# A change to a kernel

A Trainium2 kernel in raw Bass. Each change is traced through the code before it is run; then its result is given, and at the end why.

## The inputs

From the reference program:

~~~python
D_MODEL = 1024
BATCH = 1
SEQ = 512
DEPTH = 2
CHUNK = 64
N_EVEN = (DEPTH + 1) // 2
N_ODD = DEPTH // 2
LRU_WIDTH = 512
LRU_BLOCKS = 8
LRU_BLOCK = LRU_WIDTH // LRU_BLOCKS
LRU_CONV = 4
LRU_C = 8.0
SB_HEADS = 8
SB_HEAD_DIM = 64
SB_WIDTH = SB_HEADS * SB_HEAD_DIM
SB_QBLOCK = 128
EVEN_IN = 2 * LRU_WIDTH + 3 * SB_WIDTH
EVEN_MIX = LRU_WIDTH + SB_WIDTH
SW_HEADS = 16
SW_KV_HEADS = 4
SW_GROUPS = SW_HEADS // SW_KV_HEADS
SW_HEAD_DIM = 64
SW_WINDOW = 128
SW_WINDOW_CHUNKS = SW_WINDOW // CHUNK
ODD_IN = (SW_HEADS + 2 * SW_KV_HEADS) * SW_HEAD_DIM
ROPE_THETA = 10000.0
D_FF = 2816
FFN_CONV = 3
RMS_EPS = 1e-6
kernel_name = "hybrid_rglru_stickbreak_swa_convffn"
~~~

The reference program's inputs, by name, type and shape:

~~~text
x: float32 [1, 512, 1024]
positions: int32 [1, 512]
even_w_in: float32 [1, 1024, 2560]
even_conv_w: float32 [1, 4, 512]
even_conv_b: float32 [1, 512]
lru_w_a: float32 [1, 8, 64, 64]
lru_b_a: float32 [1, 8, 64]
lru_w_x: float32 [1, 8, 64, 64]
lru_b_x: float32 [1, 8, 64]
lru_lambda: float32 [1, 512]
even_w_out: float32 [1, 1024, 1024]
odd_w_qkv: float32 [1, 1024, 1536]
odd_sinks: float32 [1, 16]
odd_w_o: float32 [1, 1024, 1024]
ffn_w_up: float32 [2, 1024, 5632]
ffn_conv_w: float32 [2, 3, 5632]
ffn_conv_b: float32 [2, 5632]
ffn_w_down: float32 [2, 2816, 1024]
norm_mix_pre: float32 [2, 1024]
norm_mix_post: float32 [2, 1024]
norm_ffn_pre: float32 [2, 1024]
norm_ffn_post: float32 [2, 1024]
~~~

## The kernel

This version passes the check below. Parts that the changes do not touch are left out, as marked.

~~~python
from contextlib import ExitStack
import numpy as np
import concourse.bass as bass
from concourse import mybir
F32 = mybir.dt.float32
F32R = mybir.dt.float32r
BF16 = mybir.dt.bfloat16
I32 = mybir.dt.int32
ALU = mybir.AluOpType
ACT = mybir.ActivationFunctionType
AX = mybir.AxisListType
P = 128
T = 512
D = 1024
DT = D // P
TT = T // P
LRU = 512
LT = LRU // P
HD = 64
SB_HEADS = 8
PAIRS = SB_HEADS // 2
F = 2816
FT = F // P
CHUNK = 64
NCH = T // CHUNK
KV = 4
EPS = 1e-6
SCALE = HD ** -0.5
MASKED = -1e30
RING = 3
UK = 8
DOWN_K = [(0, 8), (8, 16), (16, FT)]
WIDE_K = [(0, 4), (4, 8), (8, 12), (12, 16), (16, 20), (20, FT)]
WIDE_TAIL = 4
N_IN, N_OUT, N_UP, N_DOWN, N_QKV = 10, 4, FT, 4 * len(DOWN_K), 6
U_IN = 0
U_OUT = [N_IN, 0]
U_UP = [U_OUT[0] + N_OUT, 0]
U_DOWN = [U_UP[0] + N_UP, 0]
U_QKV = U_DOWN[0] + N_DOWN
U_OUT[1] = U_QKV + N_QKV
U_UP[1] = U_OUT[1] + N_OUT
U_DOWN[1] = U_UP[1] + N_UP
N_UNITS = U_DOWN[1] + N_DOWN
G_SHIFT = N_DOWN - 4
HALF = T // 2
N_BOUNDARY = 3
V_CONV = 64
V_CONVB, V_BA, V_BX, V_LAM = V_CONV + 16, V_CONV + 20, V_CONV + 24, V_CONV + 28
V_ROWS0 = V_LAM + 4
V_ROWSF = 4 * 2 * FT
def group_of(u):
    shift = 0
    for layer in range(2):
        if u >= U_DOWN[layer] + N_DOWN:
            shift += G_SHIFT
        elif u >= U_DOWN[layer]:
            return U_DOWN[layer] - shift + (u - U_DOWN[layer]) // len(DOWN_K)
    return u - shift
G_QKV = group_of(U_QKV)
G_OUT1 = group_of(U_OUT[1])
U_V = U_QKV + 2
ROPE_UNITS = [U_QKV + j for j in (0, 1, 3, 4, 5)]
U_LAST_OUT = U_OUT[1] + 3
U_OUT_END = U_OUT[0] + N_OUT - 1
OWN_SLOT = U_UP + [U_LAST_OUT, U_OUT_END]
SW_STEPS = 2 * KV
HALVED = {U_UP[0], U_UP[0] + 1, U_QKV, U_QKV + 1, U_UP[1], U_UP[1] + 1}
def post_squares(bi):
    return 8 * bi
def post_sums(bi):
    return (0, 11, 11 + 7)[bi]
def last_square(bi, h):
    return 6 + h if bi == 1 else 4 + 3 * h
def pre_sums(p):
    return (DT - 1) * p
def a_halves(bi):
    return (0, 3, 4)[bi]
def full_tiles(bi):
    return (0, 1, 4)[bi]
def evacuated(g):
    return g + 1 - N_IN if g < G_QKV else g + 1 - N_IN - N_QKV
def dmas_of(u):
    for layer in range(2):
        if U_UP[layer] <= u < U_DOWN[layer]:
            return 2
    return 1
def slot(u):
    if u in OWN_SLOT:
        return RING + OWN_SLOT.index(u)
    return (u - sum(u > x for x in OWN_SLOT)) % RING
def slot_before(u):
    return max((v for v in range(u) if slot(v) == slot(u)), default=-1)
def loaded_at(u):
    return 16 * sum(dmas_of(v) for v in range(2, u + 1) if slot(v) == slot(u))
def build(nc, io, out):
    es = ExitStack()
    def sem(name):
        return es.enter_context(nc.semaphore(name))
    base = (nc.sbuf_base + 31) // 32 * 32
    where = [base]
    def at(name, shape, dt, offset):
        return nc.alloc_sbuf_tensor_at(name, shape, dt, offset=offset)
    def size(shape, dt):
        n = 2 if dt == BF16 else 4
        for s in shape[1:]:
            n *= s
        return (n + 31) // 32 * 32
    def begin_at(r):
        where[0] += (r - where[0]) % 512
    def place(name, shape, dt):
        t = at(name, shape, dt, where[0])
        where[0] += size(shape, dt)
        return t
    w_raw, w_lo, w_hi = [], [], []
    for s in range(RING):
        w_lo.append(at(f"w_lo{s}", [P, UK, 2, P], F32R, where[0]))
        w_raw.append(place(f"w_raw{s}", [P, UK, 2, P], F32))
        w_hi.append(place(f"w_hi{s}", [P, UK, 2, P], F32R))
    x = place("x", [P, DT, T], F32)
    m_at = where[0]
    m = at("m", [P, DT, T], F32, m_at)
    hx_hi = place("hx_hi", [P, DT, T], F32R)
    hx_lo_f32 = at("hx_lo_f32", [P, DT, T], F32, where[0])
    hx_lo = place("hx_lo", [P, DT, T], F32R)
    const = place("const", [P, 4 * P + 2], F32)
    ident, ones, tri, mask = (const[:, P * i:P * i + P] for i in range(4))
    inv_freq, rope_sign = const[:, 4 * P:4 * P + 1], const[:, 4 * P + 1:4 * P + 2]
    const_r = place("const_r", [P, 4 * P], F32R)
    tri_r, ones_r, ident_r, mask_r = (const_r[:, P * i:P * i + P] for i in range(4))
    vec = place("vec", [P, V_ROWS0 + 2 * V_ROWSF], F32)
    nlam = place("nlam", [P, LT], F32)
    plam = place("plam", [P, LT], F32)
    narrow = place("narrow", [P, 10, 8], F32)
    std = place("std", [P, TT], F32)
    rcol = place("rcol", [P, TT], F32)
    sink = place("sink", [P, 8], F32)
    nsink = place("nsink", [P, 8], F32)
    sink_row = place("sink_row", [P, 16], F32)
    rbc = place("rbc", [P, T], F32)
    tables_at = where[0]
    cos_t = place("cos_t", [P, T], F32)
    sin_t = place("sin_t", [P, T], F32)
    sumsq_at = where[0]
    sumsq = place("sumsq", [P, T], F32)
    tmp0 = where[0]
    ug = place("ug", [P, T], F32)
    uv = place("uv", [P, T], F32)
    cg = place("cg", [P, T], F32)
    cv = place("cv", [P, T], F32)
    begin_at(128)
    g0 = where[0]
    big0 = g0 + 320
    g_hi = place("g_hi", [P, FT, T], F32R)
    g_lo = place("g_lo", [P, FT, T], F32R)
    where[0] += big0 - g0
    assert where[0] <= nc.sbuf_usable_end, (where[0], nc.sbuf_usable_end)
    sq = [at(f"sq{b}", [P, T], F32, tmp0 + (0, 2, 3)[b] * T * 4) for b in range(3)]
    diag = at("diag", [P, TT, P], F32, tmp0 + T * 4)
    class big:
        at_ = big0
    def inbig(name, shape, dt):
        t = at(name, shape, dt, big.at_)
        big.at_ += size(shape, dt)
        assert big.at_ <= where[0], name
        return t
    SPAN = sum(T - P * j for j in range(TT))
    TAIL = 3 * P
    def block_at(j, q):
        return {0: 0, 1: T, 2: 2 * T}[q - j] + P * j if q - j < 3 else T + TAIL
    yb_hi = inbig("yb_hi", [P, LT, T], F32R)
    yb_lo = inbig("yb_lo", [P, LT, T], F32R)
    v0 = inbig("v0", [P, TT, LRU], F32)
    q_at = big.at_
    qT = inbig("qT", [P, LT, T], F32)
    K_AT = [big.at_, sumsq_at, tmp0 + 2 * T * 4, tmp0 + 3 * T * 4]
    kT = [inbig("kT0", [P, T], F32), sumsq] + [at(f"kT{2 + i}", [P, T], F32, tmp0 + (2 + i) * T * 4) for i in range(2)]
    sp, sp_lo, sp_hi, z_s = [], [], [], []
    for e in range(2):
        sp_lo.append(at(f"sp_lo{e}", [P, SPAN], F32R, big.at_))
        sp.append(inbig(f"sp{e}", [P, SPAN], F32))
        z_s.append(at(f"z_s{e}", [P, SPAN], F32, big.at_))
        sp_hi.append(inbig(f"sp_hi{e}", [P, SPAN], F32R))
    tail, tail_lo, tail_hi = [], [], []
    for h in range(SB_HEADS):
        p = h // 2
        here = q_at + p * T * 4 if h % 2 == 0 else K_AT[p]
        tail.append(at(f"tail{h}", [P, TAIL], F32, here))
        tail_lo.append(at(f"tail_lo{h}", [P, TAIL], F32R, here))
        tail_hi.append(at(f"tail_hi{h}", [P, TAIL], F32R, big0 + (h % 2) * LT * T * 4 + p * T * 4))
    warm = at("warm", [P, HALF], F32, big0)
    lru0 = big.at_
    xc = inbig("xc", [P, LT, T], F32)
    ya_hi = at("ya_hi", [P, LT, T], F32R, big.at_)
    lru_a = at("lru_a", [P, LT, T], F32, big.at_)
    lru_r = inbig("lru_r", [P, LT, T], F32)
    ya_lo = at("ya_lo", [P, LT, T], F32R, big.at_)
    lru_i = inbig("lru_i", [P, LT, T], F32)
    gr = at("gr", [P, LT, T], F32, big.at_)
    xc_sw = at("xc_sw", [P, LT, T], F32, big.at_)
    lru_th = inbig("lru_th", [P, LT, T], F32)
    x_in = at("x_in", [P, TT, D], F32, lru0)
    vrow = at("vrow", [P, 5, P], F32, lru0 + TT * D * 4)
    pos_i = at("pos_i", [P, T], I32, big.at_)
    assert big.at_ + T * 4 <= nc.sbuf_usable_end
    gate_w = at("gate_w", [P, 2, LT, P], F32, tables_at)
    ang, turns, angc = (at(n, [P, T], F32, big0 + (24 + i) * T * 4) for i, n in enumerate(("ang", "turns", "angc")))
    for layer in range(2):
        x_at = big0 + (1 + layer) * DT * T * 4
        w_lo.append(at(f"w_lo_x{layer}", [P, UK, 2, P], F32R, x_at))
        w_raw.append(at(f"w_raw_x{layer}", [P, UK, 2, P], F32, x_at))
        w_hi.append(at(f"w_hi_x{layer}", [P, UK, 2, P], F32R, x_at + DT * T * 4))
    for slots, t in ((w_lo, hx_lo), (w_raw, hx_lo_f32)):
        for u in (U_LAST_OUT, U_OUT_END):
            assert OWN_SLOT.index(u) == len(slots) - RING
            slots.append(t[:, :, HALF:T].rearrange("p k (b n) -> p k b n", b=2))
    big.at_ = big0
    y_hi = inbig("y_hi", [P, DT, T], F32R)
    y_lo = inbig("y_lo", [P, DT, T], F32R)
    mix0 = big.at_
    big.at_ = mix0
    qr = inbig("qr", [P, KV, NCH, 2, CHUNK], F32)
    kk = at("kk", [P, KV, T], F32, tmp0)
    assert tmp0 + KV * T * 4 <= big0
    v1 = inbig("v1", [P, TT, KV * HD], F32)
    v1s = inbig("v1s", [P, TT, KV * HD], F32)
    rp, rsw = [], []
    for i in range(2):
        if i:
            w_hi.append(at("w_hi_o", [P, UK, 2, P], F32R, big.at_))
        rp.append([inbig(f"rp{i}{b}", [P, T], F32) for b in range(2)])
        rsw.append([inbig(f"rsw{i}{b}", [P, T], F32) for b in range(2)])
    w_hi.append(at("w_hi_e", [P, UK, 2, P], F32R, q_at))
    prob = [inbig(f"prob{b}", [P, 8, P], F32) for b in range(2)]
    probT = [inbig(f"probT{b}", [P, 8, P], F32) for b in range(2)]
    m_tok = at("m_tok", [P, TT, D], F32, m_at)
    x_tok = at("x_tok", [P, TT, D], F32, m_at + TT * D * 4)
    last_gain = at("last_gain", [P, D], F32, tables_at)
    ps = es.enter_context(nc.psum_tensor("ps", [P, 8 * T], F32))
    def bank(b, n=1):
        return ps[:, T * b:T * (b + n)]
    OUT0_BANKS = [6, 0, 4, 2]
    def wide(w):
        return w[:].rearrange("p (k a) b n -> p k (a b n)", a=2)
    def wide_bank(half, t):
        g = group_of(U_DOWN[1])
        if half == 0:
            return bank((group_banks(g), group_banks(g) + 1, 6, 7)[t])
        return bank((group_banks(g + 2), group_banks(g + 2) + 1, turn_bank(0), turn_bank(1))[t])
    def turn_bank(i):
        return group_banks(group_of(U_DOWN[1]) + 1) + i % 2
    def tokens_of(h):
        return slice(HALF * h, HALF * h + HALF)
    def halves(t):
        return t.rearrange("p (h c) -> p h c", h=2)
    def out_tile(u, b0, b):
        if u in HALVED:
            return bank(b0, 2).rearrange("p (h b c) -> p b h c", h=2, b=2)[:, b]
        return halves(bank(b0 + b))
    def group_banks(g):
        if g == G_QKV + N_QKV - 1:
            return 0
        if g >= G_OUT1:
            return (2, 0, 4)[(g - N_IN) % 3]
        if N_IN <= g < N_IN + N_OUT:
            return OUT0_BANKS[g - N_IN]
        return 2 * (g % 3) if g < N_IN else 2 * ((g - N_IN) % 3)
    def out_half_bank(u, h):
        return bank((6, 3)[h] if u == U_LAST_OUT else group_banks(group_of(u)) + h)
    S_BANKS, T_BANK, O_BANK = 4, 6, 7
    def half_bank(n):
        return n if n < 4 else 6 + n % 2
    def gate_bank(g):
        return bank(g % 3)
    SB_OUT = 3
    def sb_set(h):
        return 3 * (h % 2)
    ident_in, warm_ready = sem("ident_in"), sem("warm_ready")
    const_in, vec_in, pos_in, gates_in, sink_in = (sem(n) for n in (
        "const_in", "vec_in", "pos_in", "gates_in", "sink_in"))
    x_loaded = [sem(f"x_loaded{q}") for q in range(4)]
    first_in = [sem(f"first_in{n}") for n in range(8)]
    first_hi, first_lo, pregain_in = sem("first_hi"), sem("first_lo"), sem("pregain_in")
    w_loaded = [sem(f"w_loaded{s}") for s in range(RING + len(OWN_SLOT))]
    w_hi_done, w_lo_done, unit_done, group_evac = (sem(n) for n in (
        "w_hi_done", "w_lo_done", "unit_done", "group_evac"))
    half_mm, half_evac = sem("half_mm"), sem("half_evac")
    consts_cast, vec_mm, vec_done, xt_mm, xt_copied = (sem(n) for n in (
        "consts_cast", "vec_mm", "vec_done", "xt_mm", "xt_copied"))
    hx_hi_done, hx_ready, post_t, x_new, m_first = (sem(n) for n in (
        "hx_hi_done", "hx_ready", "post_t", "x_new", "m_first"))
    sq_done, sum_done, ms_mm, std_done, rcol_done, diag_done, bc_mm, rbc_done = (sem(n) for n in (
        "sq_done", "sum_done", "ms_mm", "std_done", "rcol_done", "diag_done", "bc_mm", "rbc_done"))
    psq_done, psum_done, pms_mm, pstd_done, prcol_done, pdiag_done, pbc_mm = (sem(n) for n in (
        "psq_done", "psum_done", "pms_mm", "pstd_done", "prcol_done", "pdiag_done", "pbc_mm"))
    ahalf_mm, ahalf_evac = sem("ahalf_mm"), sem("ahalf_evac")
    psq_last = sem("psq_last")
    setup_v, setup_a = sem("setup_v"), sem("setup_a")
    xc_swapped = sem("xc_swapped")
    xc_center, xc_tap, gate_mm, gate_act, lru_act, lru_dve = (sem(n) for n in (
        "xc_center", "xc_tap", "gate_mm", "gate_act", "lru_act", "lru_dve"))
    y_hi_done, y_ready = sem("y_hi_done"), sem("y_ready")
    ya_hi_done, ya_ready, yb_hi_done, yb_ready = (sem(n) for n in ("ya_hi_done", "ya_ready", "yb_hi_done", "yb_ready"))
    z_mm, abs_done, exp_done, ln_done, sp_done, sp_hi_done, sp_lo_done = (sem(n) for n in (
        "z_mm", "abs_done", "exp_done", "ln_done", "sp_done", "sp_hi_done", "sp_lo_done"))
    cum_mm, w_done, av_mm = (sem(n) for n in ("cum_mm", "w_done", "av_mm"))
    tail_sum, tail_done, tail_hi_done, tail_lo_done = (sem(n) for n in ("tail_sum", "tail_done", "tail_hi_done", "tail_lo_done"))
    scaled, center, tapped, gelu_done, prod_done, g_hi_done, g_ready = (sem(n) for n in (
        "scaled", "center", "tapped", "gelu_done", "prod_done", "g_hi_done", "g_ready"))
    rope_sw = [[sem(f"rope_swapped{i}{b}") for b in range(2)] for i in range(2)]
    rope_raw, rope_tables, rope_cos, rope_mul, rope_done, v_shift, v_raw = (sem(n) for n in (
        "rope_raw", "rope_tables", "rope_cos", "rope_mul", "rope_done", "v_shift", "v_raw"))
    k_copied, sinkm_done = sem("k_copied"), sem("sinkm_done")
    s_mm, smax_done, negm_done, p_done, ex_done, sw_step, pn_done, pt_mm, pt_copied, o_mm = (sem(n) for n in (
        "s_mm", "smax_done", "negm_done", "p_done", "ex_done", "sw_step", "pn_done", "pt_mm", "pt_copied", "o_mm"))
    last_gain_in, xtok_mm, xtok_copied, mtok_mm, mtok_sq, mtok_done = (sem(n) for n in (
        "last_gain_in", "xtok_mm", "xtok_copied", "mtok_mm", "mtok_sq", "mtok_done"))
    tok_sum, tok_std, tok_rms, out_done, stored = (sem(n) for n in ("tok_sum", "tok_std", "tok_rms", "out_done", "stored"))
    PHASES = [U_IN, U_OUT[0], U_UP[0], U_DOWN[0], U_QKV, U_OUT[1], U_UP[1], U_DOWN[1]]
    FFN_TAPS = V_ROWS0
    def ffn_vec(layer, what, j):
        return FFN_TAPS + V_ROWSF * layer + 2 * FT * what + j
    def gain(which, layer, i):
        c = 16 * which + 8 * layer + i
        return vec[:, c:c + 1]
    def col(c):
        return vec[:, bass.ds(c, 1)] if not isinstance(c, int) else vec[:, c:c + 1]
    def tile_(t, i):
        return t[:, bass.ds(i, 1), :].rearrange("p a t -> p (a t)") if not isinstance(i, int) else t[:, i, :]
    def sw_kw(s, c):
        return HD if s % 2 == 0 and c == 0 else P
    def by_head(t):
        return t.rearrange("p (h c) -> p h c", h=2)
    def y_tokens(t, s):
        kv, hf = s // 2, s % 2
        return t[:, 2 * kv:2 * kv + 2, HALF * hf:HALF * hf + HALF].rearrange("p g (c t) -> p g c t", t=CHUNK)
    def values_out():
        return bank(O_BANK).rearrange("p (c g t) -> p g c t", c=4, g=2)
    def split_at(layer, u):
        return {0: u + 4, 1: None, 2: None}.get(u - U_UP[layer], u + 2)
    block = es.enter_context(nc.Block())
    def first_piece(n):
        return n % 2, slice(2 * (n // 2), 2 * (n // 2) + 2)
    def piece_signal(n, early, done):
        return done if n >= 6 else early
    def piece_wait(engine, n, early, done):
        if n >= 6:
            engine.wait_ge(done, n - 5)
        else:
            engine.wait_ge(early, n + 1)
    @block.sync
    def _(sp_):
        def slot_free(u, i=None, per=0):
            if i is not None:
                sp_.wait_ge(unit_done, i * per + (u - RING + 1))
            elif slot_before(u) >= 0:
                sp_.wait_ge(unit_done, slot_before(u) + 1)
        def load(u, src, dst=None):
            s = slot(u)
            sp_.dma_start(w_raw[s][:] if dst is None else dst, src).then_inc(w_loaded[s], 16)
        def cols(w, c0, n=2 * P):
            c = slice(c0, c0 + n) if isinstance(c0, int) else bass.ds(c0, n)
            return w[:, c].rearrange("(k p) n -> p k n", p=P)
        def whole(s, k=UK):
            return w_raw[s][:, 0:k].rearrange("p k b n -> p k (b n)")
        def load_cols(u, w, c0):
            slot_free(u)
            load(u, cols(w, c0), whole(slot(u)))
        w_in, w_qkv = io["even_w_in"][0], io["odd_w_qkv"][0]
        order = [1024, 1536, 2048, 0, 256, 1280, 1792, 2304, 512, 768]
        sp_.dma_start(ident, io["consts"][:, 0:P]).then_inc(ident_in, 16)
        xv = io["x"][0].rearrange("(t p) d -> p t d", p=P)
        for q in range(4):
            sp_.dma_start(x_in[:, :, 256 * q:256 * q + 256], xv[:, :, 256 * q:256 * q + 256]).then_inc(x_loaded[q], 16)
            for n in (2 * q, 2 * q + 1):
                u, ks = first_piece(n)
                sp_.dma_start(w_raw[u][:, ks].rearrange("p k b n -> p k (b n)"),
                              cols(w_in, order[u])[:, ks]).then_inc(first_in[n], 16)
            if q == 0:
                sp_.dma_start(const[:, P:4 * P + 2], io["consts"][:, P:4 * P + 2]).then_inc(const_in, 16)
        row = 16
        rows = [(io[n].rearrange("l (i c) -> (l i) c", c=P), 16) for n in ("norm_mix_post", "norm_ffn_pre", "norm_ffn_post")]
        rows.append((io["even_conv_w"][0].rearrange("k (i c) -> (k i) c", c=P), 16))
        rows.append((io["even_conv_b"][0].rearrange("(i c) -> i c", c=P), 4))
        rows.append((io["lru_b_a"][0].rearrange("(i a) c -> i (a c)", a=2), 4))
        rows.append((io["lru_b_x"][0].rearrange("(i a) c -> i (a c)", a=2), 4))
        rows.append((io["lru_lambda"][0].rearrange("(i c) -> i c", c=P), 4))
        for src, n in rows:
            sp_.dma_start(vrow[row:row + n, 0, :], src).then_inc(vec_in, 16)
            row += n
        for layer in range(2):
            wv = io["ffn_conv_w"][layer].rearrange("k (i c) -> (k i) c", c=P)
            bv = io["ffn_conv_b"][layer].rearrange("(i c) -> i c", c=P)
            n = 2 * FT
            sp_.dma_start(vrow[0:2 * n, 1 + 2 * layer, :], wv[0:2 * n]).then_inc(vec_in, 16)
            sp_.dma_start(vrow[0:n, 2 + 2 * layer, :], wv[2 * n:3 * n]).then_inc(vec_in, 16)
            sp_.dma_start(vrow[n:2 * n, 2 + 2 * layer, :], bv).then_inc(vec_in, 16)
        load_cols(2, w_in, order[2])
        sp_.dma_start(pos_i[:], io["positions"][0:1, :].broadcast_to([P, T])).then_inc(pos_in, 16)
        sp_.dma_start(sink_row[:], io["odd_sinks"][0:1, :].broadcast_to([P, 16])).then_inc(sink_in, 16)
        for g, name in enumerate(("lru_w_a", "lru_w_x")):
            wv = io[name][0].rearrange("(i a) c d -> a c i d", a=2)
            for a in range(2):
                r = HD * (a if g == 0 else 1 - a)
                sp_.dma_start(gate_w[r:r + HD, g, :, HD * a:HD * a + HD], wv[a]).then_inc(gates_in, 16)
        for u in range(3, N_IN):
            load_cols(u, w_in, order[u])
            if u == 8:
                sp_.wait_ge(xc_tap, 3 * LT)
                for a in range(2):
                    r = HD * (1 - a)
                    sp_.dma_start(xc_sw[r:r + HD], xc[HD * a:HD * a + HD]).then_inc(xc_swapped, 16)
        for layer in range(2):
            if layer == 1:
                def swap_halves(i):
                    for b in range(2):
                        sp_.wait_ge(rope_raw, 2 * i + b + 1)
                        for a in range(4):
                            c = a ^ 1
                            sp_.dma_start(rsw[i % 2][b][32 * a:32 * a + 32, :], rp[i % 2][b][32 * c:32 * c + 32, :]).then_inc(rope_sw[i % 2][b], 16)
                for j, c0 in enumerate((D, 0, D + KV * HD, 256)):
                    load_cols(U_QKV + j, w_qkv, c0)
                swap_halves(0)
                swap_halves(1)
                load_cols(U_QKV + 4, w_qkv, 512)
                load_cols(U_QKV + 5, w_qkv, 768)
                sp_.wait_ge(rope_done, 4)
                for kv in range(KV):
                    a, b = kv % 2, 1 - kv % 2
                    sp_.dma_start(kk[HD * b:HD * b + HD, kv, :], kk[HD * a:HD * a + HD, kv, :]).then_inc(k_copied, 16)
                sp_.wait_ge(v_raw, 4)
                sp_.dma_start(v1s[0:64, 1:TT, :], v1[64:128, 0:TT - 1, :]).then_inc(v_shift, 16)
                sp_.dma_start(v1s[64:128, 1:TT, :], v1[0:64, 1:TT, :]).then_inc(v_shift, 16)
                for i in (2, 3, 4):
                    swap_halves(i)
                    load_cols(U_OUT[1] + i - 2, io["odd_w_o"][0], 256 * (i - 2))
                sp_.wait_ge(unit_done, U_QKV + N_QKV)
                load_cols(U_LAST_OUT, io["odd_w_o"][0], 768)
                sp_.wait_ge(rope_done, 12)
                sp_.dma_start(last_gain[:], io["norm_ffn_post"][1:2, :].broadcast_to([P, D])).then_inc(last_gain_in, 16)
            if layer == 0:
                for j in range(N_OUT):
                    if U_OUT[0] + j == U_OUT_END:
                        sp_.wait_ge(unit_done, N_IN)
                    load_cols(U_OUT[0] + j, io["even_w_out"][0], 256 * j)
            w_up = io["ffn_w_up"][layer]
            def load_up(u, j, i=None):
                slot_free(u, i, RING)
                for b in range(2):
                    load(u, cols(w_up, j * P + F * b, P), w_raw[slot(u)][:, :, b, :])
            if layer == 0:
                sp_.wait_ge(av_mm, PAIRS)
            else:
                sp_.wait_ge(o_mm, SW_STEPS)
            for j in range(4):
                load_up(U_UP[layer] + j, j)
            with sp_.Fori(0, 6) as i:
                for j in range(RING):
                    load_up(U_UP[layer] + 4 + j, i * RING + (4 + j), i)
            w_down = io["ffn_w_down"][layer]
            if layer == 1:
                for half in range(2):
                    for c, (k0, k1) in enumerate(WIDE_K):
                        u = U_DOWN[1] + len(WIDE_K) * half + c
                        slot_free(u)
                        src = w_down[k0 * P:k1 * P, T * half:T * half + T].rearrange("(k p) n -> p k n", p=P)
                        load(u, src, wide(w_raw[slot(u)])[:, 0:k1 - k0])
                continue
            with sp_.Fori(0, 4) as i:
                for c, (k0, k1) in enumerate(DOWN_K):
                    u = U_DOWN[layer] + c
                    slot_free(u, i, RING)
                    src = w_down[k0 * P:k1 * P, bass.ds(i * 256, 256)].rearrange("(k p) n -> p k n", p=P)
                    load(u, src, whole(slot(u), k1 - k0))
        for t in range(TT):
            for h in range(2):
                half = slice(h * D // 2, (h + 1) * D // 2)
                sp_.wait_ge(out_done, 2 * t + h + 1)
                sp_.dma_start(out[0, P * t:P * t + P, half], m_tok[:, t, half]).then_inc(stored, 16)
        sp_.wait_ge(stored, 16 * 2 * TT)
    @block.gpsimd
    def _(pool):
        def pre_norm(p):
            for i in range(1, DT):
                pool.wait_ge(sq_done, DT * p + i + 1)
                if i == 1:
                    if p:
                        pool.wait_ge(pms_mm, 2 * p)
                    ins = pool.tensor_tensor(sumsq[:], sq[0][:], sq[1][:], ALU.add)
                else:
                    pool.wait_ge(sum_done, pre_sums(p) + i - 1)
                    ins = pool.tensor_tensor(sumsq[:], sumsq[:], sq[i % 2][:], ALU.add)
                ins.then_inc(sum_done, 1)
        def whole_sums(bi, n):
            for i in range(1, n):
                pool.wait_ge(psq_done, post_squares(bi) + i + 1)
                if i == 1:
                    pool.wait_ge(ms_mm, bi + 1)
                    ins = pool.tensor_tensor(sumsq[:], sq[0][:], sq[1][:], ALU.add)
                else:
                    pool.wait_ge(psum_done, post_sums(bi) + i - 1)
                    ins = pool.tensor_tensor(sumsq[:], sumsq[:], sq[i % 3][:], ALU.add)
                ins.then_inc(psum_done, 1)
        def half_sums(bi, h):
            for j in range(2):
                q = 2 + 3 * h + j
                pool.wait_ge(psq_done, post_squares(bi) + q + 1)
                for b in range(2):
                    pool.wait_ge(psum_done, post_sums(bi) + 1 + 5 * h + 2 * j + b)
                    pool.tensor_tensor(sumsq[:, tokens_of(h)], sumsq[:, tokens_of(h)], sq[q % 3][:, tokens_of(b)], ALU.add).then_inc(psum_done, 1)
        def last_sum(bi, h):
            q = last_square(bi, h)
            pool.wait_ge(psq_done, post_squares(bi) + q + 1)
            pool.wait_ge(psum_done, post_sums(bi) + (5 + h if bi == 1 else 5 + 5 * h))
            pool.tensor_tensor(sumsq[:, tokens_of(h)], sumsq[:, tokens_of(h)], sq[q % 3][:, 0:HALF], ALU.add).then_inc(psum_done, 1)
        pre_norm(0)
        whole_sums(0, 2)
        half_sums(0, 0)
        last_sum(0, 0)
        half_sums(0, 1)
        last_sum(0, 1)
        pre_norm(1)
        whole_sums(1, 6)
        last_sum(1, 0)
        last_sum(1, 1)
        pre_norm(2)
        whole_sums(2, 2)
        half_sums(2, 0)
        last_sum(2, 0)
        half_sums(2, 1)
        last_sum(2, 1)
        pre_norm(3)
    @block.scalar
    def _(act):
        def split_hi(u, k=UK, i=None, per=RING, cnt=0):
            s = slot(u)
            at_ = loaded_at(u)
            act.wait_ge(w_loaded[s], at_ if i is None else i * cnt + at_)
            act.activation(w_hi[s][:, 0:k], w_raw[s][:, 0:k], ACT.Copy).then_inc(w_hi_done, 1)
        def square(p, i, src):
            if i >= 2:
                act.wait_ge(sum_done, pre_sums(p) + max(1, i - 2))
            elif p:
                act.wait_ge(pms_mm, 2 * p)
            act.activation(sq[i % 2][:], src, ACT.Square).then_inc(sq_done, 1)
        def root(p):
            act.wait_ge(ms_mm, p + 1)
            act.activation(std[:], bank(7)[:, 0:TT], ACT.Sqrt, scale=1.0 / D, bias=eps).then_inc(std_done, 1)
        def post_square(bi, q, src):
            if q < 3:
                act.wait_ge(ms_mm, bi + 1)
            elif bi == 1:
                act.wait_ge(psum_done, post_sums(bi) + max(1, q - 3))
            elif q == 7:
                act.wait_ge(pms_mm, 2 * bi + 1)
            else:
                act.wait_ge(psum_done, post_sums(bi) + {3: 1, 4: 1, 5: 3, 6: 5}[q])
            if q in (last_square(bi, 0), last_square(bi, 1)):
                act.activation(sq[q % 3][:, 0:HALF], src[:, 0:HALF], ACT.Square).then_inc(psq_done, 1)
                act.activation(sq[q % 3][:, HALF:T], src[:, HALF:T], ACT.Square).then_inc(psq_last, 1)
                return
            act.activation(sq[q % 3][:], src, ACT.Square).then_inc(psq_done, 1)
        def post_root(bi, h):
            act.wait_ge(pms_mm, 2 * bi + h + 1)
            act.activation(std[:, 2 * h:2 * h + 2], bank(7)[:, 2 * h:2 * h + 2], ACT.Sqrt, scale=1.0 / D, bias=eps).then_inc(pstd_done, 1)
        eps = narrow[:, 9, 0:1]
        def first_split_hi(n):
            u, ks = first_piece(n)
            act.wait_ge(first_in[n], 16)
            act.activation(w_hi[u][:, ks], w_raw[u][:, ks], ACT.Copy).then_inc(piece_signal(n, first_hi, w_hi_done), 1)
        act.dma_start(vrow[0:16, 0, :], io["norm_mix_pre"].rearrange("l (i c) -> (l i) c", c=P)).then_inc(pregain_in, 16)
        act.preload_act_table_set("sqrt_and_others")
        for i in range(2):
            first_split_hi(i)
            if i == 0:
                act.wait_ge(vec_done, 1)
            act.wait_ge(xt_mm, i + 1)
            act.activation(hx_hi[:, i, :], bank(6 + i), ACT.Identity, scale=gain(0, 0, i)).then_inc(hx_hi_done, 1)
        for i in range(2, DT):
# ... lines 580 to 593 left out
        def sines():
            act.wait_ge(setup_v, 3)
            act.activation(sin_t[:], ang[:], ACT.Sin).then_inc(setup_a, 1)
            act.activation(cos_t[:], angc[:], ACT.Sin).then_inc(setup_a, 1)
        def z_of(h):
            return bank(sb_set(h), 3)[:, 0:SPAN]
        def sb_softplus(h):
            act.wait_ge(z_mm, h // 2 + 1)
            if h >= 2:
                act.wait_ge(cum_mm, h - 1)
            t = sp[h % 2]
            act.activation(t[:], z_of(h), ACT.Abs).then_inc(abs_done, 1)
            act.wait_ge(abs_done, h + 1)
            act.activation(t[:], t[:], ACT.Exp, scale=-1.0).then_inc(exp_done, 1)
            act.wait_ge(exp_done, h + 1)
            act.activation(t[:], t[:], ACT.Ln, bias=1.0).then_inc(ln_done, 1)
        def sb_hi(h):
            act.wait_ge(sp_done, h + 1)
            if h >= 2:
                act.wait_ge(av_mm, h // 2)
            act.activation(sp_hi[h % 2][:], sp[h % 2][:], ACT.Copy).then_inc(sp_hi_done, 1)
        def sb_tail_hi(h):
            act.wait_ge(tail_done, h + 1)
            act.activation(tail_hi[h][:], tail[h][:], ACT.Copy).then_inc(tail_hi_done, 1)
        def sb_weights(h):
            act.wait_ge(cum_mm, h + 1)
            act.activation(z_s[h % 2][:], z_of(h), ACT.Exp).then_inc(w_done, 1)
        def sb_out(p):
            act.wait_ge(av_mm, p + 1)
            act.activation(yb_hi[:, p, :], bank(SB_OUT), ACT.Copy).then_inc(yb_hi_done, 1)
        def center_tap(t):
            act.wait_ge(half_evac, 6 + t + 1)
            act.activation(xc[:, t, :], (ug, uv)[t % 2][:], ACT.Identity, scale=col(V_CONV + 12 + t),
                           bias=col(V_CONVB + t)).then_inc(xc_center, 1)
        def lru_gates():
            for t in range(LT):
                for b, (dst, bias) in enumerate(((lru_r, V_BA), (lru_i, V_BX))):
                    act.wait_ge(gate_mm, 2 * t + b + 1)
                    act.activation(dst[:, t, :], gate_bank(2 * t + b), ACT.Sigmoid, bias=col(bias + t)).then_inc(gate_act, 1)
            act.wait_ge(setup_v, 2)
            act.wait_ge(gate_act, 2 * LT)
            for t in range(LT):
                act.activation(lru_th[:, t, :], lru_r[:, t, :], ACT.Tanh, scale=plam[:, t:t + 1]).then_inc(lru_act, 1)
            act.preload_act_table_set("natural_log_exp_and_others")
        def lru_decays():
            act.wait_ge(lru_act, LT)
            for t in range(LT):
                act.activation(lru_a[:, t, :], lru_r[:, t, :], ACT.Exp, scale=nlam[:, t:t + 1]).then_inc(lru_act, 1)
# ... lines 642 to 687 left out
        def whole_squares(bi, i, u):
            for b in range(2):
                if b == 0:
                    act.wait_ge(m_first, full_tiles(bi) + i + 1)
                else:
                    act.wait_ge(unit_done, u + 1)
                post_square(bi, 2 * i + b, bank(group_banks(group_of(u)) + b))
        def half_square(bi, h, j, u):
            if h == 0:
                act.wait_ge(ahalf_mm, a_halves(bi) + j + 1)
            else:
                act.wait_ge(unit_done, u + 1)
            post_square(bi, 6 + h if bi == 1 else 2 + 3 * h + j, out_half_bank(u, h))
        def half_out(bi, h, j, u):
            i = 3 if bi == 1 else 1 + j
            half_square(bi, h, j, u)
            act.activation(m[:, 2 * i:2 * i + 2, tokens_of(h)], halves(out_half_bank(u, h)),
                           ACT.Copy).then_inc(group_evac if h else ahalf_evac, 1)
        def raw(i):
            u = ROPE_UNITS[i]
            act.wait_ge(unit_done, u + 1)
            if i >= 2:
                act.wait_ge(rope_done, 2 * i)
            for b in range(2):
                act.activation(halves(rp[i % 2][b][:]), out_tile(u, group_banks(group_of(u)), b), ACT.Copy,
                               scale=SCALE if i else 1.0).then_inc(rope_raw, 1)
        def boundary(bi, which, layer, last, splits):
            def hi(h, i):
                act.wait_ge(x_new, 2 * DT * bi + DT * h + i + 1)
                act.activation(hx_hi[:, i, tokens_of(h)], x[:, i, tokens_of(h)], ACT.Identity,
                               scale=gain(which, layer, i)).then_inc(hx_hi_done, 1)
# ... lines 719 to 741 left out
        def out_projection(layer):
            u = U_OUT[layer]
            whole_squares(2 * layer, 0, u)
            split_hi(u + 4)
# ... lines 746 to 763 left out
        def token_squares(half, t):
            if half == 0 and t == TT - 1:
                act.wait_ge(unit_done, U_DOWN[1] + len(WIDE_K))
            else:
                act.wait_ge(mtok_mm, (TT - 1) * half + t + 1)
            if TT * half + t >= 2:
                act.wait_ge(mtok_sq, TT * half + t - 1)
            act.activation(sq[t % 2][:], wide_bank(half, t), ACT.Square, accum_out=narrow[:, t, half:half + 1]).then_inc(mtok_sq, 1)
# ... lines 772 to 837 left out
        def sw_copy(s, q):
            act.wait_ge(pt_mm, 2 * s + q + 1)
            if s >= 2:
                act.wait_ge(o_mm, s - 1)
            act.activation(probT[s % 2][:, 4 * q:4 * q + 4, :], bank(T_BANK).rearrange("p (e k) -> p e k", k=P),
                           ACT.Copy).then_inc(pt_copied, 1)
        def sw_out(s):
            act.wait_ge(o_mm, s + 1)
            act.activation(y_tokens(y_hi, s), values_out(), ACT.Copy).then_inc(y_hi_done, 1)
# ... lines 847 to 864 left out
    def _(dve):
        def split_lo(u, k=UK, i=None):
            s = slot(u)
            dve.wait_ge(w_hi_done, u + 1 if i is None else i * RING + (u + 1))
            dve.tensor_tensor(w_lo[s][:, 0:k], w_raw[s][:, 0:k], w_hi[s][:, 0:k], ALU.subtract).then_inc(w_lo_done, 1)
        def split_lo_part(u, k0, k1):
            s = slot(u)
            dve.wait_ge(w_hi_done, u + 1)
            ins = dve.tensor_tensor(w_lo[s][:, k0:k1], w_raw[s][:, k0:k1], w_hi[s][:, k0:k1], ALU.subtract)
            if k1 == UK:
                ins.then_inc(w_lo_done, 1)
        def inverse_rms(p):
            dve.wait_ge(std_done, p + 1)
            if p:
                dve.wait_ge(pdiag_done, 2 * p)
            dve.reciprocal(rcol[:], std[:]).then_inc(rcol_done, 1)
            dve.wait_ge(rcol_done, p + 1)
            for t in range(TT):
                ins = dve.tensor_scalar(diag[:, t, :], ident, rcol[:, t:t + 1], None, ALU.mult)
            ins.then_inc(diag_done, 1)
        def post_inverse(bi, h):
            dve.wait_ge(pstd_done, 2 * bi + h + 1)
            dve.reciprocal(rcol[:, 2 * h:2 * h + 2], std[:, 2 * h:2 * h + 2]).then_inc(prcol_done, 1)
            dve.wait_ge(prcol_done, 2 * bi + h + 1)
            for t in (2 * h, 2 * h + 1):
                ins = dve.tensor_scalar(diag[:, t, :], ident, rcol[:, t:t + 1], None, ALU.mult)
            ins.then_inc(pdiag_done, 1)
        def spread(p):
            dve.wait_ge(bc_mm, p + 1)
            dve.tensor_copy(rbc[:], bank(6 if p else 4)).then_inc(rbc_done, 1)
        dve.memset(narrow[:, 9, 0:1], EPS)
        dve.memset(warm[:], 1.0).then_inc(warm_ready, 1)
        def first_split_lo(n):
            u, ks = first_piece(n)
            piece_wait(dve, n, first_hi, w_hi_done)
            dve.tensor_tensor(w_lo[u][:, ks], w_raw[u][:, ks], w_hi[u][:, ks], ALU.subtract).then_inc(piece_signal(n, first_lo, w_lo_done), 1)
        dve.wait_ge(vec_mm, 1)
        dve.tensor_copy(vec[:, 0:16], bank(5)[:, 0:16]).then_inc(vec_done, 1)
# ... lines 903 to 936 left out
        def step(ins):
            made[0] += 1
            ins.then_inc(chain, 1)
            dve.wait_ge(chain, made[0])
# ... lines 941 to 972 left out
        def rotary_signs():
            dve.wait_ge(setup_a, 3)
            step(dve.tensor_scalar(sin_t[:], sin_t[:], rope_sign, None, ALU.mult))
            dve.wait_ge(sink_in, 16)
            v = sink_row[:].rearrange("p (k g h) -> p g k h", g=2, h=2)
            for g in range(2):
                step(dve.tensor_copy(sink[64 * g:64 * g + 64, :].rearrange("p (h k) -> p k h", h=2), v[64 * g:64 * g + 64, g]))
            step(dve.tensor_scalar(nsink[:], sink[:], -1.0, None, ALU.mult))
        def z_of(h):
            return bank(sb_set(h), 3)[:, 0:SPAN]
        def sb_softplus(h):
            dve.wait_ge(ln_done, h + 1)
            t = sp[h % 2]
            dve.scalar_tensor_tensor(out=t[:], in0=z_of(h), scalar=0.0, in1=t[:], op0=ALU.max, op1=ALU.add).then_inc(sp_done, 1)
        def sb_lo(h):
            dve.wait_ge(sp_hi_done, h + 1)
            dve.wait_ge(tail_done, h + 1)
            dve.tensor_tensor(sp_lo[h % 2][:], sp[h % 2][:], sp_hi[h % 2][:], ALU.subtract).then_inc(sp_lo_done, 1)
        def sb_tail(h):
            t = sp[h % 2]
            dve.wait_ge(sp_done, h + 1)
            dve.tensor_tensor(tail[h][:, 0:2 * P], t[:, T + P:T + TAIL], t[:, 2 * P:T], ALU.add).then_inc(tail_sum, 1)
            dve.wait_ge(tail_sum, h + 1)
            dve.tensor_tensor(tail[h][:, 2 * P:TAIL], t[:, 2 * T + P:SPAN], tail[h][:, P:2 * P], ALU.add).then_inc(tail_done, 1)
        def sb_tail_lo(h):
            dve.wait_ge(tail_hi_done, h + 1)
            dve.tensor_tensor(tail_lo[h][:], tail[h][:], tail_hi[h][:], ALU.subtract).then_inc(tail_lo_done, 1)
        def sb_out(p):
            dve.wait_ge(yb_hi_done, p + 1)
            dve.tensor_tensor(yb_lo[:, p, :], bank(SB_OUT), yb_hi[:, p, :], ALU.subtract).then_inc(yb_ready, 1)
        def half_done(n):
            if n % 2:
                dve.wait_ge(unit_done, n // 2 + 1)
            else:
                dve.wait_ge(half_mm, n // 2 + 1)
        def evac_q(n, t):
            half_done(n)
            dve.tensor_tensor(qT[:, t, :], bank(half_bank(n)), rbc[:], ALU.mult).then_inc(half_evac, 1)
        def evac_k(n, t):
            half_done(n)
            dve.scalar_tensor_tensor(out=kT[t][:], in0=bank(half_bank(n)), scalar=SCALE, in1=rbc[:],
                                     op0=ALU.mult, op1=ALU.mult).then_inc(half_evac, 1)
        def evac_v(n, c0):
            half_done(n)
            for t in (2 * (n % 2), 2 * (n % 2) + 1):
                ins = dve.tensor_scalar(v0[:, t, c0:c0 + 256], bank(half_bank(n))[:, 256 * (t % 2):256 * (t % 2) + 256], rcol[:, t:t + 1], None, ALU.mult)
            ins.then_inc(half_evac, 1)
        def evac_xr(n, t):
            half_done(n)
            if t >= 2:
                dve.wait_ge(xc_tap, 3 * (t - 1))
            dve.tensor_tensor((ug, uv)[t % 2][:], bank(half_bank(n)), rbc[:], ALU.mult).then_inc(half_evac, 1)
        def taps(t):
            dve.wait_ge(xc_center, t + 1)
            for s in range(1, 4):
                if s > 1:
                    dve.wait_ge(xc_tap, 3 * t + s - 1)
                dve.scalar_tensor_tensor(out=xc[:, t, s:], in0=(ug, uv)[t % 2][:, 0:T - s], scalar=col(V_CONV + 4 * (3 - s) + t),
                                         in1=xc[:, t, s:], op0=ALU.mult, op1=ALU.add).then_inc(xc_tap, 1)
        def evac_gr(n, t):
            half_done(n)
            dve.tensor_tensor(gr[:, t, :], bank(half_bank(n)), rbc[:], ALU.mult).then_inc(half_evac, 1)
# ... lines 1035 to 1115 left out
        def m_copy(bi, i, u):
            for b in range(2):
                dve.wait_ge(psq_done, post_squares(bi) + 2 * i + b + 1)
                ins = dve.tensor_copy(m[:, 2 * i + b, :], bank(group_banks(group_of(u)) + b))
            ins.then_inc(group_evac, 1)
        def out_projection(layer):
            u = U_OUT[layer]
            m_copy(2 * layer, 0, u)
            split_lo(u + 4)
# ... lines 1125 to 1136 left out
            def add(h, i):
                dve.wait_ge(post_t, 2 * DT * bi + DT * h + i + 1)
                dve.tensor_tensor(x[:, i, tokens_of(h)], x[:, i, tokens_of(h)], bank(6 + h)[:, HALF:T], ALU.add).then_inc(x_new, 1)
            def lo(h, i):
                dve.wait_ge(hx_hi_done, DT + 2 * DT * bi + DT * h + i + 1)
                dve.scalar_tensor_tensor(out=hx_lo[:, i, tokens_of(h)], in0=x[:, i, tokens_of(h)], scalar=gain(*pre, i),
                                         in1=hx_hi[:, i, tokens_of(h)], op0=ALU.mult, op1=ALU.subtract).then_inc(hx_ready, 1)
# ... lines 1144 to 1212 left out
        def last_down():
            n = len(WIDE_K)
            for half in range(2):
                for c in range(n):
                    v = U_DOWN[1] + n * half + c + 2
                    if v < N_UNITS:
                        k0, k1 = WIDE_K[(c + 2) % n]
                        split_lo(v, 2 * (k1 - k0))
                for t in range(TT):
                    token_gains(half, t)
# ... lines 1223 to 1269 left out
        def sink_of(t, s):
            return by_head(t[:])[:, :, s // 2:s // 2 + 1].broadcast_to([P, 2, 4])
# ... lines 1272 to 1303 left out
        def sw_lo(s):
            dve.wait_ge(y_hi_done, s + 1)
            dve.tensor_tensor(y_tokens(y_lo, s), values_out(), y_tokens(y_hi, s), ALU.subtract).then_inc(y_ready, 1)
# ... lines 1307 to 1332 left out
    def _(pe):
        def three(dst, s_hi, s_lo, r_hi, r_lo, first, last):
            pe.matmul(dst, s_hi, r_hi, start=first, stop=False)
            pe.matmul(dst, s_hi, r_lo, start=False, stop=False)
            return pe.matmul(dst, s_lo, r_hi, start=False, stop=last)
        def unit_ready(u, i=None):
            pe.wait_ge(w_lo_done, u + 1 if i is None else i * RING + (u + 1))
# ... lines 1340 to 1350 left out
        def weights(u, k, b):
            s = slot(u)
            return w_hi[s][:, k, b, :], w_lo[s][:, k, b, :]
        def columns(u, ks, src, b0, k_first=0, k_last=UK - 1, koff=0, signal_first=False, hooks=None):
            for b in range(2):
                for k in ks:
                    if hooks and (b, k) in hooks:
                        hooks[b, k]()
                    last = three(bank(b0 + b), *weights(u, k, b), src[0][:, k + koff, :], src[1][:, k + koff, :],
                                 k + koff == k_first, k + koff == k_last)
                if signal_first and b == 0:
                    last.then_inc(m_first, 1)
            return last
        def tokens(u, b0, hooks):
            s = slot(u)
            for t in range(TT):
                dst = ps[:, T * b0 + 256 * t:T * b0 + 256 * t + 256]
                tt = slice(P * t, P * t + P)
                for k in range(UK):
                    if (t, k) in hooks:
                        hooks[t, k]()
                    r = [w[s][:, k].rearrange("p b n -> p (b n)") for w in (w_hi, w_lo)]
                    last = three(dst, hx_hi[:, k, tt], hx_lo[:, k, tt], r[0], r[1], k == 0, k == UK - 1)
            return last
# ... lines 1375 to 1377 left out
        def mean_square(p):
            if p:
                pe.wait_ge(pstd_done, 2 * p)
            pe.wait_ge(sum_done, pre_sums(p + 1))
            for t in range(TT):
                last = pe.matmul(bank(7)[:, t:t + 1], sumsq[:, P * t:P * t + P], ones[:, 0:1], start=t == 0, stop=t == TT - 1)
            last.then_inc(ms_mm, 1)
# ... lines 1385 to 1398 left out
        def post_spread(bi, h):
            pe.wait_ge(pdiag_done, 2 * bi + h + 1)
            if h:
                pe.wait_ge(pstd_done, 2 * bi + 2)
            elif bi == 2:
                pe.wait_ge(ahalf_evac, a_halves(2) + 3)
            pe.matmul(bank(6 + h)[:, 0:HALF], ones, diag[:, 2 * h:2 * h + 2, :].rearrange("p t c -> p (t c)"),
                      start=True, stop=True).then_inc(pbc_mm, 1)
        def spread(n):
            pe.wait_ge(diag_done, n + 1)
            pe.matmul(bank(6 if n else 4), ones, diag[:].rearrange("p t c -> p (t c)"), start=True, stop=True).then_inc(bc_mm, 1)
# ... lines 1410 to 1443 left out
        def unit(u, src, i=None, hooks=None):
            g = group_of(u)
            banks_free(g, i)
            unit_ready(u, i)
            columns(u, range(UK), src, group_banks(g), signal_first=src is y, hooks=hooks).then_inc(unit_done, 1)
        def keep_warm(n):
            for _ in range(n):
                pe.matmul(bank(4)[:, 0:HALF], warm[:, 0:P], warm[:], start=True, stop=True)
# ... lines 1452 to 1456 left out
        def turn(i):
            pe.wait_ge(x_loaded[i // 2], 16)
            if i >= 2:
                pe.wait_ge(xt_copied, i - 1)
            for t in range(TT):
                last = pe.transpose(bank(6 + i % 2)[:, P * t:P * t + P], x_in[:, t, P * i:P * i + P], ident)
            last.then_inc(xt_mm, 1)
        def turn_vectors():
            pe.wait_ge(vec_in, 16 * 14)
            pe.wait_ge(vec_done, 1)
            c = 0
            for r, n in enumerate([V_ROWS0] + [4 * FT] * 4):
                last = pe.transpose(bank(5)[:, c:c + n], vrow[0:n, r, :], ident[0:n, 0:n])
                c += n
            last.then_inc(vec_mm, 1)
# ... lines 1472 to 1474 left out
        def fill_start(k):
            if k + 2 < DT:
                turn(k + 2)
            if k == DT - 2:
                turn_vectors()
        def start_ready(k):
            pe.wait_ge(hx_ready, k + 1)
            if k % 2 == 0:
                piece_wait(pe, k, first_lo, w_lo_done)
                piece_wait(pe, k + 1, first_lo, w_lo_done)
        first_two(start_ready, fill_start)
        def half(n, between=None):
# ... lines 1487 to 1493 left out
            if u in (2, 7):
                for t in (2 * b, 2 * b + 1):
                    tt = slice(P * t, P * t + P)
                    for k in range(UK):
                        if between:
                            between(UK * (t % 2) + k)
                        r = [w[slot(u)][:, k].rearrange("p b n -> p (b n)") for w in (w_hi, w_lo)]
                        last = three(dst[:, 256 * (t % 2):256 * (t % 2) + 256], hx_hi[:, k, tt], hx_lo[:, k, tt], r[0], r[1], k == 0, k == UK - 1)
            else:
# ... lines 1503 to 1539 left out
        def weights_of(e, j, q0, q1):
            if q1 - q0 == 1:
                return z_s[e][:, block_at(j, q0):block_at(j, q0) + P]
            return z_s[e][:].rearrange("p (m c) -> p m c", c=P)[:, j:j + TT * (q1 - q0 - 1) + 1:TT]
        def sb_av(p):
            pe.wait_ge(w_done, 2 * p + 2)
            if p in (0, 2):
                pe.wait_ge(half_evac, 6 if p == 0 else 16)
            for j, q0, q1 in ((0, 0, 3), (0, 3, 4), (1, 1, 4), (2, 2, 4), (3, 3, 4)):
                for e in range(2):
                    c = HD * (2 * p + e)
                    last = pe.matmul(bank(SB_OUT)[HD * e:HD * e + HD, P * q0:P * q1], v0[:, j, c:c + HD], weights_of(e, j, q0, q1),
                                     start=j == q0 == 0, stop=j == TT - 1, skip_group_check=True)
            last.then_inc(av_mm, 1)
# ... lines 1554 to 1566 left out
        def lru_gates(k):
            t = {0: 0, 2: 1, 3: 2, 4: 3}.get(k)
            if t is not None:
                lru_gate(t)
        def mixer_out(layer, k):
            if layer == 1:
                return y_hi[:, k, :], y_lo[:, k, :]
            return (ya_hi[:, k, :], ya_lo[:, k, :]) if k < LT else (yb_hi[:, k - LT, :], yb_lo[:, k - LT, :])
        def out_whole(layer, ks, first=False, end=False):
            u = U_OUT[layer]
            for k in ks:
                for b in range(2):
                    last = three(bank(group_banks(group_of(u)) + b), *weights(u, k, b), *mixer_out(layer, k),
                                 first and k == ks[0], end and k == ks[-1])
                    if end and k == ks[-1] and b == 0:
                        last.then_inc(m_first, 1)
            if end:
                last.then_inc(unit_done, 1)
        def out_half(layer, j, h, k, first, last):
            u = U_OUT[layer] + j
            hi, lo = mixer_out(layer, k)
            for b in range(2):
                dst = out_half_bank(u, h)[:, tokens_of(b)]
                ins = three(dst, *weights(u, k, b), hi[:, tokens_of(h)], lo[:, tokens_of(h)], first and b == 0, last and b == 1)
            return ins
        def down_half(u, h, k, k0):
            for b in range(2):
                dst = bank(group_banks(group_of(u)) + h)[:, tokens_of(b)]
                ins = three(dst, *weights(u, k - k0, b), g_hi[:, k, tokens_of(h)], g_lo[:, k, tokens_of(h)],
                            k == 0 and b == 0, k == FT - 1 and b == 1)
            return ins
        def first_half(u, h, k):
            for b in range(2):
                dst = bank(group_banks(group_of(u)) + h)[:, tokens_of(b)]
                ins = three(dst, *weights(u, k, b), hx_hi[:, k, tokens_of(h)], hx_lo[:, k, tokens_of(h)], k == 0 and b == 0,
                            k == UK - 1 and b == 1)
            return ins
        def first_norm(n):
            if n == 3:
                pe.wait_ge(xt_copied, DT)
                mean_square(0)
            if n == 9:
                spread(0)
# ... lines 1610 to 1725 left out
        def wide_part(half, t, c):
            u = U_DOWN[1] + len(WIDE_K) * half + c
            k0, k1 = WIDE_K[c]
            r_hi, r_lo = wide(w_hi[slot(u)]), wide(w_lo[slot(u)])
            for k in range(k0, k1):
                last = three(wide_bank(half, t), g_hi[:, k, P * t:P * t + P], g_lo[:, k, P * t:P * t + P],
                             r_hi[:, k - k0], r_lo[:, k - k0], k == 0, k == FT - 1)
            return last
        def turn_x(c):
            for i in (2 * c, 2 * c + 1):
                if i >= 2:
                    pe.wait_ge(xtok_copied, i - 1)
                for t in range(TT):
                    last = pe.transpose(bank(turn_bank(i))[:, P * t:P * t + P], x[:, i, P * t:P * t + P], ident)
                last.then_inc(xtok_mm, 1)
# ... lines 1741 to 1786 left out
        def sw_turn(s, q):
            pe.wait_ge(pn_done, 2 * s + q + 1)
            if s or q:
                pe.wait_ge(pt_copied, 2 * s + q)
            for c in range(4):
                kw = sw_kw(s, c)
                last = pe.transpose(bank(T_BANK)[0:kw, P * c:P * c + P], prob[s % 2][:, 4 * q + c, 0:kw], ident)
            last.then_inc(pt_mm, 1)
# ... lines 1795 to 1809 left out
        def out_first(ks):
            out_whole(1, ks, first=ks[0] == 0)
        def out_a(j, ks):
            for k in ks:
                last = out_half(1, j, 0, k, k == 0, k == UK - 1)
            if ks[-1] == UK - 1:
                last.then_inc(ahalf_mm, 1)
        def out_b(j, ks):
            for k in ks:
                out_half(1, j, 1, k, k == 0, False)
        def out_begin(j):
            banks_free(group_of(U_OUT[1] + j))
            unit_ready(U_OUT[1] + j)
# ... lines 1823 to 1887 left out
_INS = ["x", "positions", "even_w_in", "even_conv_w", "even_conv_b", "lru_w_a", "lru_b_a", "lru_w_x", "lru_b_x",
        "lru_lambda", "even_w_out", "odd_w_qkv", "odd_sinks", "odd_w_o", "ffn_w_up", "ffn_conv_w", "ffn_conv_b",
        "ffn_w_down", "norm_mix_pre", "norm_mix_post", "norm_ffn_pre", "norm_ffn_post"]
def _consts():
    c = np.zeros((P, 4 * P + 2), np.float32)
    s, t = np.arange(P)[:, None], np.arange(P)[None, :]
    c[:, 0:P] = s == t
    c[:, P:2 * P] = 1.0
    c[:, 2 * P:3 * P] = s >= t
    c[:, 3 * P:4 * P] = np.where(s >= t, MASKED, 0.0)
    half = HD // 2
    c[:, 4 * P] = (10000.0 ** (-np.arange(half) / half)).astype(np.float32)[np.arange(P) % half]
    c[:, 4 * P + 1] = np.where(np.arange(P) % HD < half, -1.0, 1.0)
    return c
def kernel(**inputs):
# ... lines 1903 to 1906 left out
    for name in _INS + ["consts"]:
        a = _consts() if name == "consts" else np.ascontiguousarray(inputs[name])
        arrays[f"in_{name}"] = a
        io[name] = nc.dram_tensor(f"in_{name}", a.shape, mybir.dt.from_np(a.dtype), kind="ExternalInput").ap()
    out = nc.dram_tensor("out", (1, T, D), F32, kind="ExternalOutput").ap()
# ... lines 1912 to 1915 left out
~~~

## The check

Each version is built for the chip and then run in the instruction-level simulator with its race detector on. The run must end, and the outputs must be finite and agree with the reference within bounds. A version can fail by a data race, a semaphore race, a deadlock, NaN or inf, wrong values, a read of memory that it has not written, or a refusal by the build. The simulator fills memory that was never written with NaN and refuses most reads of bytes that still belong to an earlier tile.

## Change 1, to the kernel above

~~~diff
--- before.py
+++ after.py
@@ -230,7 +230,7 @@
             w_hi.append(at("w_hi_o", [P, UK, 2, P], F32R, big.at_))
         rp.append([inbig(f"rp{i}{b}", [P, T], F32) for b in range(2)])
         rsw.append([inbig(f"rsw{i}{b}", [P, T], F32) for b in range(2)])
-    w_hi.append(at("w_hi_e", [P, UK, 2, P], F32R, q_at))
+    w_hi.append(at("w_hi_e", [P, UK, 2, P], F32R, q_at + (128 - q_at) % 512))
     prob = [inbig(f"prob{b}", [P, 8, P], F32) for b in range(2)]
     probT = [inbig(f"probT{b}", [P, 8, P], F32) for b in range(2)]
     m_tok = at("m_tok", [P, TT, D], F32, m_at)
~~~

### Trace

1. One hunk. `w_hi_e` moves from offset `q_at` to `q_at + (128 - q_at) % 512`. Its shape `[P, UK, 2, P]` F32R is unchanged, 8·2·128·4 = 8192 bytes a partition. It is `w_hi[6]`. No semaphore, bank or instruction changes.

2. Which unit uses it? `w_hi` holds three ring slots, two `w_hi_x`, `w_hi_o` (index 5) and `w_hi_e` (index 6). `OWN_SLOT = U_UP + [U_LAST_OUT, U_OUT_END]`, so slot 6 is `U_OUT_END` = 10 + 4 − 1 = 13. ScalarE writes it in `split_hi`: `act.activation(w_hi[s][:, 0:k], w_raw[s][:, 0:k], ACT.Copy)`. VectorE reads it in `split_lo`, and TensorE reads it through `weights(u, k, b)` in `out_half`.

3. How far does it move? `begin_at(128)` gives `g0 % 512 == 128`. `big0 = g0 + 320`, so its residue is 448. `yb_hi`, `yb_lo` and `v0` take 8192 bytes each, so `q_at = big0 + 24576`, also residue 448. (128 − 448) % 512 = 192. The range was [q_at, q_at+8192) and becomes [q_at+192, q_at+8384). The start stays 32-byte aligned and the range lies inside the big area, so placement is legal.

4. What lies under the last 192 bytes? `qT` is 8192 bytes, exactly the old range. `K_AT[0]` is `big.at_` = q_at+8192, where `kT0` sits, 2048 bytes. `tail[1]` and `tail_lo[1]` sit there too (`here = K_AT[0]` for h = 1, 1536 bytes). The new overlap is the first 48 floats of `kT0`, `tail1` and `tail_lo1`. `sp[0]` starts at q_at+10240 and is out of reach.

5. Are those bytes dead when unit 13 is split? Their accessors are `evac_k` (write of `kT[0]`), the TensorE scores of pair 0, `sb_tail(1)`, `sb_tail_hi(1)`, `sb_tail_lo(1)` and the cumulative matmuls of head 1. The old range covers `qT[:, 0..3]` and `tail[0]`, `tail[2]`, `tail[4]`, `tail[6]` (`q_at + p*T*4`). The write of `w_hi_e` therefore has to follow the last use of `tail_lo[6]`, in pair 3, while the new bytes belong to pair 0. The bodies of sb_z and sb_cum and the place of `split_hi(13)` are left out.

6. Printed ordering for head 1. `sb_weights(1)` has `act.wait_ge(cum_mm, 2)`, so ScalarE has seen head 1's cumulative matmuls complete. `sb_softplus(3)` waits `cum_mm >= 2` as well. `sb_softplus(0)` waits `z_mm >= 1`, which covers the pair-0 reads of `kT0`. `sb_tail_lo(1)` waits `tail_hi_done >= 2`, so ScalarE's read of `tail[1]` ends before `tail_lo[1]` is written, and TensorE consumes that before `cum_mm` reaches 2. The counts are monotone in h: whatever wait brings ScalarE past head 6 also puts it past head 1. The Trainium skill, "TensorE: Matmul & The Clock Gate", states that matmuls start and end in program order, so a later `cum_mm` increment covers head 1's matmuls.

7. Could `split_hi(13)` come early? It waits `w_loaded[6]`, and the load follows `sp_.wait_ge(unit_done, N_IN)`, so all ten input units are done, and `evac_k` of tile 0 belongs to the first ones (order 1536 is unit 1). That line alone does not order all the attention heads; the waits of step 6 do, given that the write must already follow head 6's tail.

8. Does anything write the 192 bytes while `w_hi_e` is live? In g0 terms the old range was [24896, 33088) and the new one is [25088, 33280). `g_hi` tile 16 covers [32768, 34816), and both the old and the new end fall in it, so the overlapping tiles stay 12 to 16. `w_hi_x0` is at big0+16384..24576 and ends at q_at, below the new start. `w_raw_x1` is at big0+16384..24576 and `w_hi_x1` at big0+24576..32768, both for layer 1. `ang` is at big0+49152. `g_hi` is written by the FFN, after the up units, which follow unit 13 on TensorE.

9. Layer-1 names. `qr` starts at big0+32768 = q_at+8192, so it now overlaps the last 192 bytes. It is written in the rope stage behind `raw`'s `act.wait_ge(unit_done, u + 1)` with u ≥ `U_QKV` = 48, far beyond unit 13's increment to 14. `y_lo` [16384, 32768) is written later still.

10. Reads of unwritten bytes? `split_hi` with k = UK writes all 8192 bytes under the name `w_hi_e` before `split_lo` (`w_hi_done >= 14`) and TensorE (`w_lo_done >= 14`) read them. No printed line reads `kT0` or `tail1` after pair 0.

11. Weighing. The riskiest new access is ScalarE's write over the first 192 bytes of `kT0`/`tail_lo1`, and `act.wait_ge(cum_mm, h + 1)` in `sb_weights` closes it against head 1's reads. The remaining doubt is the unseen place of `split_hi(13)`, with a data race as the failure if it stood earlier than step 5 requires. No fault follows from the printed lines, and the version should pass.

Verdict before the run: it passes the check (chance of passing: 90 in 100).

### Result

The version failed with a data race.

~~~text
RaceCondition: Single-core race (core 0)
READ(w_hi_e_165) without proper synchronization with prior op WRITE(w_hi_x0_146) which is Activation instruction #121, but this READ is only synchronized with Activation instructions through #116.
Prior Instruction I-952 : ACT Activation wait:S[w_loaded3]>=32 out=[dt.float32r@w_hi_x0_146_set:[[2048, 128], [1, 2048]]] in=[dt.float32@w_raw_x0_145_set:[[2048, 128], [1, 2048]], 0, 1, 0] func=ActivationFunctionType.Copy  update:S[w_hi_done]++1
Current Instruction I-4976 :  PE Matmult out=[dt.float32@ps_set+1280:[[4096, 128], [1, 256]]] in=[dt.float32r@yb_hi_88_set+1536:[[2048, 128], [1, 256]], dt.float32r@w_hi_e_165_set+1920:[[2048, 128], [1, 128]]] start_tensor_calc=False stop_tensor_calc=False tile_size=(128, 128) tile_position=(0, 0) 
~~~

## Trying a fix

TensorE's read of `w_hi_e` at element 1920, the last block (k 7, b 1) of `U_OUT_END`, meets ScalarE's write of `w_hi_x0` for `U_UP[0]` (`w_loaded3` at 32). That write is Activation #121; TensorE is synchronized only through #116. Layer 0 has `x_at` = big0+16384, so `w_hi_x0` is at `x_at + DT * T * 4` = big0+32768. Step 8 gave it the place of `w_raw_x0`. The changed line ends `w_hi_e` at big0+32960, 192 bytes inside `w_hi_x0`, though unit 14 is split before unit 13 is consumed. A repair by placement has to separate both buffers. Rounding down would hit `w_raw_x0`, which ends at `q_at`. Shifting `w_hi_x0` by the same 192 bytes keeps the new alignment; `w_hi_x1` needs no shift.

~~~diff
--- before.py
+++ after.py
@@ -210,5 +210,5 @@
         w_lo.append(at(f"w_lo_x{layer}", [P, UK, 2, P], F32R, x_at))
         w_raw.append(at(f"w_raw_x{layer}", [P, UK, 2, P], F32, x_at))
-        w_hi.append(at(f"w_hi_x{layer}", [P, UK, 2, P], F32R, x_at + DT * T * 4))
+        w_hi.append(at(f"w_hi_x{layer}", [P, UK, 2, P], F32R, x_at + DT * T * 4 + (1 - layer) * ((128 - x_at) % 512)))
     for slots, t in ((w_lo, hx_lo), (w_raw, hx_lo_f32)):
         for u in (U_LAST_OUT, U_OUT_END):
~~~

`w_hi_x0` becomes big0+32960 to big0+41152 and starts where `w_hi_e` ends. Its 192 new bytes lie in `z_s0` and `sp_hi0`, which it already overlapped, and its load waits for `av_mm` at `PAIRS`. It still meets `g_hi` tiles 16 to 20 only. Layer 1 keeps its place. The remaining risk is the left-out place of `split_hi(13)` against `kT0` and `tail1`; the old overlap with head 6 makes that small. Chance of passing: 92 in 100.

The patched version passed the check.

The run confirms that moving `w_hi_x0` behind the shifted `w_hi_e` removes the shared bytes and the race; the patched version was not run on a chip. The patch cures the fault, adds no wait, keeps the whole change, and gives up only 192 further bytes of `z_s0`, dead by then. A `unit_done` wait at 14 before ScalarE's split of unit 14 would order the same two accesses, but it was not tried. It would also hold back ScalarE's later squares and copies, and whether TensorE needs any of those before it ends unit 13 stands in lines left out, so a deadlock is not excluded.

## Why change 1 failed

Two buffers may not share bytes when one engine reads the earlier and another engine writes the later, unless a wait, or a chain of waits, orders that write after that read. The rule comes from the code and the message. Before the change `w_hi_e` ended exactly where `w_hi_x0` began, and only that adjacency protected these lines.

The missing order is printed. ScalarE's `out_projection` calls `split_hi(u + 4)` with u = 10 after `whole_squares`, whose only count on `unit_done` is 11, while unit 13 needs 14. The split's own wait is on the load, and the load's `av_mm` wait covers the attention heads, not unit 13.

A chip would be harmed too. The Trainium skill, "Trainium Architecture — The Big Picture", states that engines synchronize only through semaphores, so the last 48 columns of unit 13's final weight block would likely hold up-projection weights.

The trace in hindsight. Step 8 asked the right question and misplaced the buffer: "`w_hi_x0` is at big0+16384..24576 and ends at q_at, below the new start." That range belongs to `w_raw_x0` and `w_lo_x0`; the term `+ DT * T * 4` (16384) was dropped.

The layer-1 figures are false too. `w_raw_x1` is at big0+32768..40960 and `w_hi_x1` at big0+49152..57344. `w_raw_x1` also overlaps the 192 bytes, but it serves unit 58, long after unit 13, and the patched version leaves it where it was.

Step 4 listed `kT0` and the aliases `tail1` and `tail_lo1` at q_at+8192 as the whole new overlap and missed the `at` alias `w_hi_x0`. No step visited the printed `split_hi(u + 4)` in ScalarE's `out_projection`. Step 11 therefore named the wrong riskiest access, and its statement that no fault follows from the printed lines is false: the offset of `w_hi_x0` and that call are both printed. The waits quoted against `kT0` and `tail_lo1` concern earlier owners of the bytes, and the message does not name them.

To carry over. When a hand-placed SBUF buffer is shifted, work out the full offset expression of every `at` alias and list all that meet the newly covered bytes. For each, find which of the two is used first and check that a wait, or a chain of waits, puts the later one's first write after the earlier one's last access. The shifted buffer may be either of the two, and the weight slot of the next unit is an easy one to miss.
